# A change to a kernel

A Trainium2 kernel in raw Bass. Each change is traced through the code before it is run; then its result is given, and at the end why.

## The inputs

From the reference program:

~~~python
D_MODEL = 1024
BATCH = 1
SEQ = 256
DEPTH = 2
GRID_W = 64
CTX_LEN = 256
N_EVEN = (DEPTH + 1) // 2
N_ODD = DEPTH // 2
MIX_WIDTH = D_MODEL
DA_HEADS = 4
DA_DK = 64
DA_DV = 2 * DA_DK
MLA_HEADS = 4
MLA_NOPE = 128
MLA_ROPE = 64
MLA_V = 128
MLA_Q_LORA = 256
MLA_KV_LORA = 128
EV_IN = 3 * DA_HEADS * 2 * DA_DK + MLA_Q_LORA + MLA_KV_LORA + MLA_ROPE
NA_HEADS = 16
NA_DH = 64
NA_KH = 8
NA_KW = 16
D_FF = -(-8 * D_MODEL // (3 * 256)) * 256
ROPE_THETA = 10000.0
Q_BLOCK = 128
EPS = 1e-6
NEG_INF = -1e30
CHUNK = 64
PE_DIM = 256
M_HEADS = 4
M_DK = 256
M_DV = 256
M_QK = M_HEADS * M_DK
M_V = M_HEADS * M_DV
CONV_K = 4
R_HEADS = 4
R_DK = 256
R_DV = 512
R_QK = R_HEADS * R_DK
R_V = R_HEADS * R_DV
ROPE_BASE = 10000.0
D_FF_2 = 4 * D_MODEL
IN_SIZES = (M_QK, M_QK, M_V, M_V, M_HEADS, M_HEADS, R_QK, R_QK, R_V, R_V, D_MODEL, D_MODEL)
N_IN = M_QK * 2 + M_V * 2 + M_HEADS * 2 + R_QK * 2 + R_V * 2 + D_MODEL * 2
F_GATE_OFFSET = M_QK * 2 + M_V * 2 + M_HEADS
def setup_inputs(seed=0):
    out = dict(first_inputs(seed))
    for name, value in second_inputs(seed + 1).items():
        if name != "x":
            out[name + "_2"] = value
    return out
def setup_inputs(seed=0):
    import zlib
    import numpy as np
    out = dict(_drawn_inputs(seed))
    spreads = {}
    factors = {'da_q_g': 5.784,
     'da_k_g': 5.042,
     'da_lq1': 200.0,
     'da_lk1': 3.212,
     'da_lq2': 3.305,
     'mla_q_a_g': 8.0,
     'mla_kv_a_g': 5.48,
     'mla_q_g': 8.0,
     'mla_k_g': 8.0,
     'mla_kr_g': 8.0,
     'na_q_g': 8.0,
     'na_k_g': 8.0,
     'na_rpb': 5.832,
     'conv_b_2': 8.0,
     'm_norm_g_2': 3.234,
     'r_norm_g_2': 3.182,
     'b_ff2_2': 3.392,
     'norm3_g_2': 21.02,
     'b_ff1_2': 3.148}
    for name, (base, spread) in spreads.items():
        noise = np.random.default_rng([zlib.crc32(name.encode()), seed]).standard_normal(out[name].shape)
        drawn = base * np.exp(spread * noise) if base else spread * noise
        out[name] = __import__('jax').numpy.asarray(drawn.astype(out[name].dtype))
    for name, factor in factors.items():
        out[name] = (out[name] * factor).astype(out[name].dtype)
    return out
~~~

## The kernel

This version passes the check below. Parts that the changes do not touch are left out, as marked.

~~~python
from contextlib import ExitStack
import numpy as np
import concourse.bass as bass
from concourse import mybir
ALU = mybir.AluOpType
ACT = mybir.ActivationFunctionType
F32 = mybir.dt.float32
F32R = mybir.dt.float32r
AX_X = mybir.AxisListType.X
P = 128
D = 1024
KD = D // P
# ... lines 13 to 35 left out
HI_RING = 3
AHEAD = HI_RING - 1
# ... lines 38 to 44 left out
def spans(items):
    at, out = 0, {}
    for name, n in items:
        out[name] = (at, at + n)
        at += n
    return out, at
# ... lines 51 to 80 left out
class Event:
    def __init__(self, sem, name, plan):
        self.sem, self.name, self.plan, self.count = sem, name, plan, 0
    def now(self, *step, by=1):
        self.count += by
        self.plan[(self.name, step)] = self.count
        return self.sem, by
    def after(self, *step):
        return self.sem, self.plan.get((self.name, step), 1)
    def alias(self, *step):
        self.plan[(self.name, step)] = self.count
# ... lines 92 to 122 left out
def build_program(nc, plan, ins, out):
    x_d, ctx_d, chunks_d, cols_d, rows_d, tabs_d, modb_d, rel_d, brows_d, bgate_d, wgate_d, nrows_d, pT_d = ins
    ctx = ExitStack()
    with ctx:
        def sb(name, shape):
            return ctx.enter_context(nc.sbuf_tensor(name, shape, F32))
        def ev(name):
            return Event(ctx.enter_context(nc.semaphore(name)), name, plan)
# ... lines 131 to 137 left out
        def place(name, n, dt=F32, at=None):
            start = cursor[0] if at is None else at
            if at is None:
# ... lines 141 to 150 left out
        X = place("X", 4 * D)[0][:, :].rearrange("p (t d) -> p t d", t=4)
        xn_, xn_at = place("xn", 4 * D)
        xnr_, _ = place("xn_r", 4 * D, F32R, xn_at)
        G = place("G", 4096)[0]
        SCR = place("SCR", 2048)[0]
# ... lines 156 to 167 left out
        stat = place("stat", 216)[0]
# ... lines 169 to 187 left out
        xn = xn_[:, :].rearrange("p (t d) -> p t d", t=4)
# ... lines 189 to 191 left out
        v = {"z": z0, "y4": xn}
# ... lines 193 to 200 left out
        probs = {"da": free_a[:, 0:3072].rearrange("p (b i k) -> p b i k", b=3, i=2),
                 "mla": free_a[:, 0:2048].rearrange("p (b i k) -> p b i k", b=4, i=1),
                 "na": SCR[:, 0:2048].rearrange("p (b i k) -> p b i k", b=4, i=1)}
        mix4 = free_a[:, 3072:4096].rearrange("p (b k) -> p b k", b=2)
        probsT = {"da": SCR[:, 0:1024], "mla": free_a[:, 3072:4096], "na": X[:, 2, :]}
# ... lines 206 to 221 left out
        mv = free_a[:, 2048:4096].rearrange("p (t c) -> p t c", t=2)
        mo = free_b[:, 2048:4096].rearrange("p (t c) -> p t c", t=2)
        gm, gr = X[:, 2:4, :], xn[:, 2:4, :]
        hm = [xn[:, t, :] for t in range(2)]
# ... lines 226 to 228 left out
        merged = SCR[:, :].rearrange("p (t c) -> p t c", t=2)
# ... lines 230 to 233 left out
        tab_in, x_in, rel_in, wgate_in = ev("tab_in"), ev("x_in"), [ev("rel_in0"), ev("rel_in1")], ev("wgate_in")
# ... lines 235 to 240 left out
        vec_chain, act_chain = ev("vec_chain"), ev("act_chain")
# ... lines 242 to 247 left out
        cond_ready, mod_rows, mod_turned = ev("cond_ready"), ev("mod_rows"), ev("mod_turned")
# ... lines 249 to 268 left out
        def copy_plan():
# ... lines 270 to 274 left out
            for l, tiles in ((0, 4), (1, 4)):
                add(("mix", l), 8, tiles, parts(hT[4]), kind=("mod", 0))
# ... lines 277 to 303 left out
        def _(pe):
# ... lines 305 to 311 left out
            def take_raw(st, l):
                c = state["c"]
                state["c"] += 1
                plan.setdefault(("first chunk", st, l), c)
                pe.wait_ge(*w_in[c % RING].after(c))
                return c, ring[:, c % RING, :].rearrange("p (k n) -> p k n", k=KC)
            def take_chunk(st, l, k_tiles=KC):
                c = state["c"]
                state["c"] += 1
                plan.setdefault(("first chunk", st, l), c)
# ... lines 322 to 327 left out
            def ends(mm, c, st, l, j, g=0):
                mm.then_inc(*projected.now(st, l, j, g))
                plan[("last chunk", st, l, j)] = c
# ... lines 331 to 337 left out
            def project_tok(st, l, n, k_tiles, lhs, groups=1, freed=stored, n0=0, biased=False, need=None):
                for j in range(n0, n0 + n):
                    if biased:
                        plan[("bias", state["c"])] = state["b"]
                        state["b"] += 1
                    for kg in range(-(-k_tiles // KC)):
# ... lines 344 to 346 left out
                        for g in range(groups):
# ... lines 348 to 357 left out
                            elif g == groups - 1:
                                mm.then_inc(*projected.now(("chunk", c)))
                        used(c)
            def project_feat(st, l, n, rhs, groups=1, freed=stored, n0=0, need=None):
                for j in range(n0, n0 + n):
                    for kg in range(2):
# ... lines 364 to 366 left out
                        for g in range(groups):
# ... lines 368 to 379 left out
                            elif g == groups - 1:
                                mm.then_inc(*projected.now(("chunk", c)))
# ... lines 382 to 403 left out
            def norm(key, tiles):
                turn(key, KD, tiles, lambda b, t: xn[:, t, b * P:(b + 1) * P], ready=lambda t: normed.after(key, t))
                return copied(key)
# ... lines 407 to 455 left out
            def modulation(l, part):
                if l == 0:
                    pe.wait_ge(*cond_ready.after())
                cond = small[:, 0:16].rearrange("p (k c) -> p k c", c=2)
                def turn_rows(j):
                    if (l, j) == (0, 0):
                        pe.wait_ge(*tab_in.after())
                    pe.wait_ge(*mod_rows.after(l, j))
                    for s in range(4):
                        at = 8 * j + 2 * s
                        mm = pe.transpose(PS[:, 4, at:at + 2], SCR[0:2, (j % 4) * 512 + s * P:(j % 4) * 512 + s * P + P],
                                          ident[0:2, 0:2])
                    mm.then_inc(*mod_turned.now(l, j))
                j0 = sum(MOD_PARTS[l][:part])
                claim(4)
                for j in range(j0, j0 + MOD_PARTS[l][part]):
                    claim(j % 4)
                    for kg in range(2):
                        c, w = take_raw("mod", l)
                        for kt in range(4):
                            mm = pe.matmul(PS[0:2, j % 4, :], cond[:, 4 * kg + kt, :], w[:, kt, :],
                                           start=kg == 0 and kt == 0, stop=kg == 1 and kt == 3)
                        mm.then_inc(*projected.now("mod", l, j, kg))
                        used(c)
                    reader[j % 4] = mod_rows.after(l, j)
                    if j > j0:
                        turn_rows(j - 1)
                turn_rows(j)
                reader[4] = mod_stored.after(l, part)
# ... lines 485 to 492 left out
            def even_attention():
                gates(0)
                modulation(1, 0)
# ... lines 496 to 501 left out
                modulation(1, 1)
# ... lines 503 to 507 left out
                for st, first, k_tiles, width in (("uq", 0, 2, 384), ("ukv", 2, 1, 512)):
                    c, w = take_chunk(st, 0, 1)
                    for t in range(4):
                        pair = t % 2
                        claim(2 * pair, 2 * pair + 1)
                        for half in range(2):
                            for kt in range(k_tiles):
                                at = kt * 2 * width + half * width
                                mm = product(PS[:, 2 * pair + half, 0:width], tokens(cT)(first + kt, t),
                                             [a[:, 0, at:at + width] for a in w], kt == 0, kt == k_tiles - 1)
# ... lines 518 to 520 left out
                modulation(1, 2)
# ... lines 522 to 528 left out
                modulation(1, 3)
            def swiglu(l, tiles):
                g = tiles // 2
                need = norm(("ffn", l), tiles)
# ... lines 533 to 539 left out
            modulation(0, 0)
            need = norm(("mix", 0), 4)
            project_tok("ev_in", 0, 4, KD, tokens(hT[4]), 2, need=need)
            even_attention()
            turn("y0", KD, 4, lambda b, t: xn[:, t, b * P:(b + 1) * P], ready=lambda t: y_ready.after("ev", 0))
            project_tok("w_out", 0, 2, KD, tokens(hT[4]), 2, need=copied("y0"))
            swiglu(0, 4)
            need = norm(("mix", 1), 4)
# ... lines 548 to 558 left out
            def scores_pair(l, kind, h, qkT):
                b = 4 if kind == "m" else 4 + h % 2
                claim(b)
                for s in range(2):
                    cols = slice(0, 256) if s == 0 else slice(256, 384)
                    for j in range(2):
                        mm = pe.matmul(PS[:, b, cols], qkT[:, 8 + 2 * h + j, s * P:(s + 1) * P],
# ... lines 566 to 573 left out
            def values_pair(l, kind, h, val, dv):
                pe.wait_ge(*probs_ready.after(kind, l, h))
                pb = SCR[:, 384 * (h % 2):384 * (h % 2) + 384]
# ... lines 577 to 588 left out
            for l in range(2):
                lhs = tokens(hT[2])
                pe.wait_ge(*norm(("n1", l), 2)(1))
# ... lines 592 to 594 left out
                for gate in range(2):
                    for kt in range(KD):
                        at = (l * KD + kt) * 8 + 4 * gate
                        mm = product(PS[0:4, 4, gate * 256:gate * 256 + 256], (wgh[:, at:at + 4], wgl[:, at:at + 4]),
# ... lines 599 to 610 left out
                project_tok("mv", l, 2, KD, lhs, biased=True)
# ... lines 612 to 614 left out
                for h in range(R_H):
                    scores_pair(l, "m", h, mqkT)
                    project_tok("rv", l, 1, KD, lhs, n0=h, biased=True)
                    if h >= 1:
                        values_pair(l, "m", h - 1, mv, 256)
                project_tok("rg", l, 1, KD, lhs, biased=True)
                values_pair(l, "m", R_H - 1, mv, 256)
# ... lines 622 to 636 left out
                need = norm(("n2", l), 2)
                for part in range(2):
                    project_feat("ff1", l, 4, hT[2], freed=ff_acted, n0=4 * part, need=need)
                    need = None
                    for nb in range(2):
                        if part == 1:
                            plan[("bias", state["c"])] = state["b"]
                            state["b"] += 1
                        for kg in range(4):
# ... lines 646 to 658 left out
                            else:
                                mm.then_inc(*projected.now(("chunk", c)))
                            used(c)
                need = norm(("n3", l), 2)
                project_tok("pe_g", l, 2, KD, lhs, freed=tok_acted, need=need)
                pe.wait_ge(*pT_ready.after(l))
                c, w = take_chunk("w_pe", l, 2)
                for j in range(2):
                    claim(2 * j, 2 * j + 1)
                    for t in range(2):
                        for kt in range(2):
                            at = kt * 256 + t * P
                            mm = product(PS[:, 2 * j + t, :], [a[:, at:at + P] for a in pT2],
                                         [a[:, kt, j * 512:(j + 1) * 512] for a in w], kt == 0, kt == 1)
                    ends(mm, c, "w_pe", l, j)
                    reader[2 * j] = reader[2 * j + 1] = stored.after("w_pe", l, j, 0)
                used(c)
            plan["split chunks"] = split
        @block.sync
        def _(sp):
            def first(st, l):
                return plan.get(("first chunk", st, l), -9)
            sp.dma_start(colt[:, :], cols_d).then_inc(*cols_in.now(by=16))
            sp.dma_start(ring[:, 0, :], chunks_d[0]).then_inc(*w_in[0].now(0, by=16))
            sp.dma_start(tabt[:, :], tabs_d).then_inc(*tab_in.now(by=16))
            sp.dma_start(rowt[:, :], rows_d.partition_broadcast(P)).then_inc(*tab_in.now(by=16))
# ... lines 685 to 691 stand in the diff
                    sp.dma_start(bgate[:, :, :], bgate_d).then_inc(*wgate_in.now(by=16))
                if c >= RING:
                    sp.wait_ge(*projected.after("used", c - RING))
                if c == first("w_out", 1) + AHEAD:
                    for part in range(2):
                        if part == 0:
                            sp.wait_ge(*projected.after("od_kv", 1, 3, 1))
                        else:
                            sp.wait_ge(*turned.after("nak", 7))
                            sp.wait_ge(*copied_v.after("nak", 6))
                            sp.wait_ge(*copied_s.after("nak", 7))
                        heads = slice(part * 8, part * 8 + 8)
                        for t in range(TX):
                            for half in range(2):
                                row0 = NA_KH - 1 - (2 * t + half)
                                src = rel_d[:, heads, row0:row0 + NA_ROWS, :].rearrange("q h i c -> q h (i c)")
                                sp.dma_start(v["rel"][part][64 * half:64 * half + 64, t], src
                                             ).then_inc(*rel_in[part].now(by=16))
                for l in range(2):
                    if c == first("mqk", l) + RING:
                        sp.wait_ge(*(x_ready.after("ffn_out", 1) if l == 0 else x_ready.after("w_pe", 0)))
# ... lines 713 to 717 left out
                if ("bias", c - 2) in plan:
                    b = plan[("bias", c - 2)]
# ... lines 720 to 724 left out
            sp.dma_start(out, xn[:, 0:2, :]).then_inc(*out_done.now(by=16))
            sp.wait_ge(out_done.sem, out_done.count)
        @block.gpsimd
        def _(pool):
# ... lines 729 to 736 left out
            for c in plan["split chunks"]:
                if c == plan.get(("first chunk", "uq", 0)):
                    diagonals(0)
                if c == plan.get(("first chunk", "w_out", 1)):
# ... lines 741 to 745 left out
        def _(act):
            def link(ins, e=act_chain, *key):
                ins.then_inc(*e.now(*key))
                act.wait_ge(e.sem, e.count)
            chunks_left = list(plan["split chunks"])
            def split_to(c):
                while c is not None and chunks_left and chunks_left[0] <= c:
                    n = chunks_left.pop(0)
                    act.wait_ge(*w_in[n % RING].after(n))
                    if n >= HI_RING:
                        act.wait_ge(*projected.after("used", n - HI_RING))
                    act.activation(w_hi[:, n % HI_RING, :], ring[:, n % RING, :], ACT.Copy).then_inc(*hi_ready.now(n))
            def split_for(st, l, j):
                c = plan.get(("last chunk", st, l, j))
                split_to(c if c is None else c + AHEAD)
            def copy_turned(key):
                nb, tiles, width, dst, kind = copies[key]
                for b in range(nb):
                    src = PS[0:width, 4 + b % 4, 0:tiles * P]
                    if kind == "plain":
                        if b % 2:
                            act.wait_ge(*turned.after(key, b))
                            act.activation(dst(b), src, ACT.Copy).then_inc(*copied_s.now(key, b))
                    elif kind == "parts":
                        act.wait_ge(*turned.after(key, b))
                        act.activation(dst(b)[0], src, ACT.Copy).then_inc(*copied_s.now(key, b))
                    elif kind[0] == "gain":
                        act.wait_ge(*turned.after(key, b))
                        act.activation(dst(b)[0], src, ACT.Copy, scale=gain_of(key, b)).then_inc(*copied_s.now(key, b))
                    else:
                        act.wait_ge(*shifted.after(key, b))
                        act.activation(dst(b)[0], SCR[:, 512 * (b % 4):512 * (b % 4) + tiles * P],
                                       ACT.Copy).then_inc(*copied_s.now(key, b))
            def norm(key, tiles, st=None, l=None, j0=0):
                for half in range(2):
                    if st:
                        split_for(st, l, j0 + half)
                    for t in range(tiles):
                        if st:
                            act.wait_ge(*x_ready.after(st, l, j0 + half, t // 2, t % 2))
                        cols = slice(512 * half, 512 * half + 512)
                        at = 12 * half + t
                        link(act.activation(SCR[:, 0:512], X[:, t, cols], ACT.Square, accum_out=stat[:, at:at + 1]))
                        if half == 1:
                            link(act.activation(stat[:, 4 + t:5 + t], stat[:, 12 + t:13 + t], ACT.Sqrt,
                                                bias=stat[:, 16 + t:17 + t], scale=1.0 / D), root_ready, key, t)
# ... lines 792 to 798 stand in the diff
                link(act.activation(stat[:, 64:64 + n], stat[:, 0:n], ACT.Sqrt, bias=eps, scale=1.0 / d),
                     root_ready, key)
            def attend(ph):
                us = units[ph]
                probT = probsT[ph].rearrange("p (b k) -> p b k", b=2)
                def exps(u):
                    d = us[u]
                    s, _, _, slot = attention_banks(ph, u)
                    act.wait_ge(*max_ready.after(ph, u))
                    for i in range(len(d["scores"])):
                        k = 2 * (u % 4) + i
                        ins = act.activation(probs[ph][:, slot, i, 0:d["nk"]], PS[:, s + i, 0:d["nk"]], ACT.Exp,
                                             bias=stat[:, 192 + k:193 + k], scale=d["scale"],
                                             accum_out=stat[:, 200 + k:201 + k])
                    ins.then_inc(*exp_ready.now(ph, u))
                def copy_probs(u):
                    act.wait_ge(*probs_turned.after(ph, u))
                    act.activation(probT[:, u % 2, 0:us[u]["nk"]], PS[:, attention_banks(ph, u)[1], 0:us[u]["nk"]],
                                   ACT.Copy).then_inc(*probsT_ready.now(ph, u))
                exps(0)
                exps(1)
# ... lines 820 to 827 left out
                                   ACT.Copy).then_inc(*acted.now("gates", l, n))
            def modulation(l, j0, n):
                for j in range(j0, j0 + n):
                    act.wait_ge(*projected.after("mod", l, j, 1))
                    if j >= 4:
                        act.wait_ge(*mod_turned.after(l, j - 4))
                    act.activation(SCR[0:2, (j % 4) * 512:(j % 4) * 512 + 512], PS[0:2, j % 4, :],
                                   ACT.Copy).then_inc(*mod_rows.now(l, j))
            def swiglu(l, tiles):
                norm(("ffn", l), tiles, "w_out", l)
                for j in range(11):
                    for g in range(tiles // 2):
                        pair = (j * (tiles // 2) + g) % 2
                        split_for("ffn_in", l, j)
                        act.wait_ge(*projected.after("ffn_in", l, j, g))
                        if j * (tiles // 2) + g >= 2:
                            jj, gg = divmod(j * (tiles // 2) + g - 2, tiles // 2)
                            act.wait_ge(*stored.after("hidden", l, jj, gg))
                        act.activation(SCR[:, pair * 512:pair * 512 + 512], PS[:, 2 * pair, :],
                                       ACT.Silu).then_inc(*unit_acted.now("ffn_in", l, j, g))
            act.wait_ge(*cols_in.after())
# ... lines 849 to 859 stand in the diff
            modulation(1, 0, 3)
            copy_turned("daq")
            copy_turned("dak")
            attend("da")
            root("cq", 4, 256)
            root("ckv", 4, 128)
            modulation(1, 3, 2)
            root("kr", 4, 64)
            modulation(1, 5, 2)
            split_for("ukv", 0, 3)
            copy_turned("mlac")
            root("mlaq", 16, 192)
            modulation(1, 7, 2)
            root("mlak", 16, 128)
            modulation(1, 9, 1)
            copy_turned("qn")
            copy_turned("qr")
            copy_turned("kn")
            attend("mla")
            split_to(plan.get(("first chunk", "w_out", 0), -AHEAD) + AHEAD - 1)
            root("dao", 16, 128)
            modulation(1, 10, 2)
            copy_turned("y0")
            swiglu(0, 4)
            norm(("mix", 1), 4, "ffn_out", 0, 4)
            split_for("od_q", 1, 1)
            root("naq", 32, 64)
            split_for("od_kv", 1, 1)
            root("nak", 64, 64)
            split_for("od_kv", 1, 3)
            gates(1)
            copy_turned("naq")
            copy_turned("nak")
            attend("na")
            swiglu(1, 2)
            def in_place(st, l, n, buf, func, n0=0):
                for j in range(n0, n0 + n):
                    split_for(st, l, j)
# ... lines 898 to 900 left out
            for l in range(2):
                norm(("n1", l), 2, *(("ffn_out", 1) if l == 0 else ("w_pe", 0)))
                act.wait_ge(*gate_abs.after(l))
                link(act.activation(gt[:, 2, :], gt[:, 2, :], ACT.Exp, scale=-1.0))
                link(act.activation(gt[:, 2, :], gt[:, 2, :], ACT.Ln, bias=small[0:4, 60:61], scale=1.0), gate_act, l)
                def silu(j):
                    act.wait_ge(*qk_ready.after("mqk", l, j, 0))
                    act.activation(mqkT[:, 4 * j:4 * j + 4, :], mqkT[:, 4 * j:4 * j + 4, :],
                                   ACT.Silu).then_inc(*qk_ready_act.now("m", l, j))
                for j in range(4):
                    conv_in = conv_ins[j % 2]
                    split_for("mqk", l, j)
                    act.wait_ge(*projected.after("mqk", l, j, 0))
                    act.wait_ge(*(qk_ready.after("mqk", l, j - 2, 0) if j >= 2 else const_ready.after("pad", l)))
                    for s in range(4):
                        ins = act.activation(conv_in[:, s, 3:259],
                                             PS[:, 2 * (j % 2) + s // 2, (s % 2) * 256:(s % 2) * 256 + 256], ACT.Identity,
                                             bias=col("b_mqk")[:, l * 16 + j * 4 + s:l * 16 + j * 4 + s + 1])
                    link(ins, unit_acted, "mqk", l, j, 0)
                    for s in range(4):
                        ch = j * 4 + s
                        ins = act.activation(mqkT[:, ch, :], conv_in[:, s, 0:256], ACT.Identity,
                                             bias=col("conv_b")[:, l * 16 + ch:l * 16 + ch + 1],
                                             scale=col("conv_w")[:, l * 64 + ch:l * 64 + ch + 1])
# ... lines 925 to 930 stand in the diff
                act.activation(small[:, 24:32], PS[:, 5, 0:8], ACT.Copy).then_inc(*gate_cols.now(l))
                in_place("mo", l, 2, mo, ACT.Sigmoid)
                rope_in = SCR[:, 0:1024].rearrange("p (s t) -> p s t", s=4)
                for j in range(4):
                    split_for("rqk", l, j)
                    act.wait_ge(*projected.after("rqk", l, j, 0))
                    act.wait_ge(*(qk_ready.after("rqk", l, j - 1, 0) if j else qk_ready.after("mqk", l, 3, 0)))
                    for s in range(4):
                        ins = act.activation(rope_in[:, s, :],
                                             PS[:, 2 * (j % 2) + s // 2, (s % 2) * 256:(s % 2) * 256 + 256], ACT.Identity,
                                             bias=col("b_rqk")[:, l * 16 + j * 4 + s:l * 16 + j * 4 + s + 1])
                    ins.then_inc(*unit_acted.now("rqk", l, j, 0))
                def root_of(k):
                    act.wait_ge(*sums_ready.after(k, l))
                    view = stat[:, 128:144].rearrange("p (n s) -> p n s", s=2)
                    link(act.activation(stat[:, 144:152], view[:, :, 1], ACT.Sqrt, bias=eps, scale=1.0), root_ready, k, l)
                for h in range(R_H):
                    if h:
                        split_for("rv", l, h - 1)
                    act.wait_ge(*exp_arg.after(l, h))
                    e = SCR[:, 768 + 384 * (h % 2):1152 + 384 * (h % 2)]
# ... lines 952 to 957 left out
                copy_turned(("ym", l))
                root_of("hr")
                split_for("w_bm", l, 1)
                copy_turned(("yr", l))
                split_for("w_br", l, 1)
                copy_turned(("mg", l))
                norm(("n2", l), 2, "w_out2", l)
                for j in range(8):
                    pair = j % 2
                    split_for("ff1", l, j)
# ... lines 968 to 970 left out
                    for s in range(4):
                        ins = act.activation(SCR[:, 1024 * pair + 256 * s:1024 * pair + 256 * s + 256],
# ... lines 973 to 975 left out
                norm(("n3", l), 2, "ff2", l)
                for j in range(2):
                    split_for("pe_g", l, j)
# ... lines 979 to 981 left out
            norm("out", 2, "w_pe", 1)
        @block.vector
        def _(dve):
            def link(ins, e=vec_chain, *key):
                ins.then_inc(*e.now(*key))
                dve.wait_ge(e.sem, e.count)
            def copy_turned(key):
                nb, tiles, width, dst, kind = copies[key]
                def shift(b):
                    dve.wait_ge(*turned.after(key, b))
                    k, m = kind[1], modc[key[1]]
                    for i in range(tiles // 2):
                        at = 512 * (b % 4) + 256 * i
                        ins = dve.tensor_scalar(SCR[:, at:at + 256], PS[:, 4 + b % 4, 256 * i:256 * i + 256],
                                                m[:, (k + 1) * 8 + b, i:i + 1], m[:, k * 8 + b, i:i + 1],
                                                ALU.mult, ALU.add)
                    ins.then_inc(*shifted.now(key, b))
                for b in range(nb):
                    src = PS[0:width, 4 + b % 4, 0:tiles * P]
                    if kind == "plain":
                        if b % 2 == 0:
                            dve.wait_ge(*turned.after(key, b))
                            dve.tensor_copy(dst(b), src).then_inc(*copied_v.now(key, b))
                        continue
                    if kind[0] == "mod":
                        if b == 0:
                            shift(0)
                        if b + 1 < nb:
                            shift(b + 1)
                    dve.wait_ge(*copied_s.after(key, b))
                    hi, lo = dst(b)
                    if kind == "parts":
                        ins = dve.tensor_tensor(lo, src, hi.bitcast(F32), ALU.subtract)
                    elif kind[0] == "gain":
                        ins = dve.scalar_tensor_tensor(lo, src, gain_of(key, b), hi.bitcast(F32), ALU.mult, ALU.subtract)
                    else:
                        ins = dve.tensor_tensor(lo, SCR[:, 512 * (b % 4):512 * (b % 4) + tiles * P], hi.bitcast(F32),
                                                ALU.subtract)
                    ins.then_inc(*copied_v.now(key, b))
            def split(pair, src):
                link(dve.tensor_copy(pair[0], src))
                return dve.tensor_tensor(pair[1], src, pair[0].bitcast(F32), ALU.subtract)
            def norm(key, tiles):
                for t in range(tiles):
                    dve.wait_ge(*root_ready.after(key, t))
# ... lines 1027 to 1033 stand in the diff
                    a = a.unsqueeze(1)
                return a.to_broadcast(shape)
            def group_rms(key, x4, sq, gains):
                _, t, g, d = x4.shape
                n = t * g
                sq4 = sq[:, 0:n * d].rearrange("p (t g d) -> p t g d", t=t, g=g)
                link(dve.tensor_tensor(sq4, x4, x4, ALU.mult))
                link(dve.tensor_reduce(stat[:, 0:n], sq[:, 0:n * d].rearrange("p (n d) -> p n d", d=d), AX_X, ALU.add),
                     sums_ready, key)
                dve.wait_ge(*root_ready.after(key))
                link(dve.reciprocal(stat[:, 128:128 + n], stat[:, 64:64 + n]))
                r4 = stat[:, 128:128 + n].rearrange("p (t g) -> p t g", t=t).unsqueeze(3).to_broadcast([P, t, g, d])
                link(dve.tensor_tensor(x4, x4, r4, ALU.mult))
                for lo, hi, gain in gains:
                    part = x4[:, :, lo:hi, :]
                    link(dve.tensor_tensor(part, part, bc(gain, [P, t, hi - lo, d]), ALU.mult))
            def rope(x5, t, tmp):
                g = x5.shape[1]
                cos = bc(tab("cos").rearrange("p (t r j) -> p t r j", t=2, r=2)[:, t], [P, g, 2, 16])
                sin = bc(tab("sin").rearrange("p (t r j) -> p t r j", t=2, r=2)[:, t], [P, g, 2, 16])
                a, b, c, d = (tmp[:, i * g * 32:(i + 1) * g * 32].rearrange("p (g r j) -> p g r j", g=g, r=2)
# ... lines 1055 to 1064 left out
            def attend(ph):
                us = units[ph]
                def maxes(u):
# ... lines 1068 to 1075 left out
                    m = stat[:, 208:208 + n]
                    link(dve.tensor_reduce(m, PS[:, s:s + n, 0:d["nk"]], AX_X, ALU.max))
                    o = 192 + 2 * (u % 4)
                    link(dve.tensor_scalar(stat[:, o:o + n], m, -d["scale"], None, ALU.mult), max_ready, ph, u)
                def norms(u):
                    if ph == "mla":
                        return
                    o, r, nk = 200 + 2 * (u % 4), stat[:, 212 + u % 4:213 + u % 4], us[u]["nk"]
                    slot = attention_banks(ph, u)[3]
                    dve.wait_ge(*exp_ready.after(ph, u))
                    if ph == "na":
                        link(dve.reciprocal(r, stat[:, o:o + 1]))
                        dve.tensor_scalar(diag[:, u % 2, :], ident, r, None, ALU.mult).then_inc(*probs_ready.now(ph, u))
                        return
                    link(dve.reciprocal(r, stat[:, o + 1:o + 2]))
                    link(dve.scalar_tensor_tensor(r, stat[:, o:o + 1], neg_lam, r, ALU.mult, ALU.mult))
# ... lines 1092 to 1094 left out
                def outs(u):
# ... lines 1096 to 1101 left out
                    o, r = 200 + 2 * (u % 4), stat[:, 212 + u % 4:213 + u % 4]
                    dve.wait_ge(*exp_ready.after(ph, u))
                    link(dve.reciprocal(r, stat[:, o:o + 1]))
# ... lines 1105 to 1117 left out
            def modulation(l, part):
                if l == 0:
                    dve.wait_ge(*modb_in.after())
                j0 = sum(MOD_PARTS[l][:part])
                n = MOD_PARTS[l][part]
                dve.wait_ge(*mod_turned.after(l, j0 + n - 1))
                m = modc[l][:, 4 * j0:4 * (j0 + n), :]
                bias = mod_bias[:, l, 4 * j0:4 * (j0 + n)].unsqueeze(2).to_broadcast([P, 4 * n, 2])
                link(dve.tensor_tensor(m, PS[:, 4, 8 * j0:8 * (j0 + n)].rearrange("p (k c) -> p k c", c=2), bias, ALU.add),
                     mod_stored, l, part)
                if part + 1 < len(MOD_PARTS[l]):
                    return
                for kind, name in ((1, "mix_g"), (4, "ffn_g")):
                    m = modc[l][:, kind * 8:kind * 8 + 8, :]
                    g = col(name)[:, l * 8:l * 8 + 8].unsqueeze(2).to_broadcast([P, 8, 2])
                    link(dve.scalar_tensor_tensor(m, m, 1.0, g, ALU.add, ALU.mult),
                         *((mod_ready, l) if kind == 4 else (vec_chain,)))
            def gated_add(st, l, j, g, pair, gate_of, xs):
                tmp = SCR[:, 1024:2048].rearrange("p (t n) -> p t n", t=2)
# ... lines 1137 to 1144 left out
            def residual(st, l, n, groups, gates, n0=0):
                for j in range(n0, n0 + n):
                    for g in range(groups):
                        pair = (j * groups + g) % 2
                        cols = slice((j % 2) * 512, (j % 2) * 512 + 512)
                        dve.wait_ge(*projected.after(st, l, j, g))
                        gated_add(st, l, j, g, pair, [gates[g][:, cols]] * 2, X[:, 2 * g:2 * g + 2, cols])
# ... lines 1152 to 1158 left out
            def swiglu(l, tiles):
                g_n = tiles // 2
                norm(("ffn", l), tiles)
                n0 = 0
                for part, n in enumerate(FF_PARTS[l]):
                    for j in range(n0, n0 + n):
                        for g in range(g_n):
                            pair = (j * g_n + g) % 2
                            dve.wait_ge(*unit_acted.after("ffn_in", l, j, g))
                            s = SCR[:, pair * 512:pair * 512 + 512]
                            link(dve.tensor_tensor(s, s, PS[:, 2 * pair + 1, :], ALU.mult), stored, "ffn_in", l, j, g)
                            k = 2 * (j - n0)
                            split([a[:, k:k + 2, g * 256:(g + 1) * 256] for a in ffT[l]],
                                  s.rearrange("p (s t) -> p s t", s=2)).then_inc(*stored.now("hidden", l, j, g))
                    n0 += n
                    residual("ffn_out", l, 2, g_n, [gate(l, 5, g) for g in range(g_n)], 2 * part)
            def add_mask(part):
                dve.wait_ge(*rel_in[part].after())
                rel = v["rel"][part].rearrange("p t h (i c) -> p (t h i) c", i=NA_ROWS)
                link(dve.tensor_tensor(rel, rel, bc(tab("na_mask"), [P, rel.shape[1], GRID_W]), ALU.add))
            dve.memset(small[:, 60:61], 1.0)
            link(dve.memset(eps, EPS), const_ready)
            dve.wait_ge(*cols_in.after())
            dve.wait_ge(*tab_in.after())
            link(dve.tensor_tensor(SCR[:, 0:128], row("lq"), row("lk"), ALU.mult))
            link(dve.tensor_reduce(small[:, 18:20], SCR[:, 0:128].rearrange("p (a d) -> p a d", a=2), AX_X, ALU.add),
                 lam_logit)
# ... lines 1186 to 1193 stand in the diff
            group_rms("da", qk, squares, [(0, 8, row("da_q_g")), (8, 16, row("da_k_g"))])
            for t in range(TX):
                rope(halves(qk[:, t]), t, squares)
            link(dve.memset(small[:, 16:17], 0.0), pre_turn, "da")
            modulation(1, 0)
            copy_turned("daq")
            copy_turned("dak")
            attend("da")
            group_rms("cq", z0[:, :, 1536:1792].unsqueeze(2), squares, [(0, 1, row("mla_q_a_g"))])
            group_rms("ckv", z0[:, :, 1792:1920].unsqueeze(2), squares, [(0, 1, row("mla_kv_a_g"))])
            kr = z0[:, :, 1920:1984].unsqueeze(2)
            group_rms("kr", kr, squares, [(0, 1, row("mla_kr_g"))])
            for t in range(TX):
                rope(halves(kr[:, t]), t, squares)
            link(dve.memset(small[:, 16:17], 0.0), pre_turn, "mla_c")
            modulation(1, 1)
            copy_turned("mlac")
            copy_turned("mlakr")
            for st, dst, w in (("uq", q_l0, 384), ("ukv", v["kv"], 512)):
                for t in range(4):
                    dve.wait_ge(*projected.after(st, 0, t, 0))
# ... lines 1215 to 1224 left out
            modulation(1, 2)
            for k in ("qn", "qr", "kn"):
                copy_turned(k)
            attend("mla")
            dve.wait_ge(y_out.sem, y_out.count)
            yd = xn[:, :, 0:512].rearrange("p t (g d) -> p t g d", g=4)
            group_rms("dao", yd, squares, [(0, 4, row("da_out_g"))])
            link(dve.tensor_scalar(xn[:, :, 0:512], xn[:, :, 0:512], 1.0 - LAM_INIT, None, ALU.mult), y_ready, "ev", 0)
            modulation(1, 3)
            copy_turned("y0")
# ... lines 1235 to 1237 left out
            norm(("mix", 1), 4)
# ... lines 1239 to 1247 left out
            copy_turned("naq")
            copy_turned("nak")
# ... lines 1250 to 1266 left out
            def layer_norms(l, key, h_buf, width, gain, gate_buf):
                link(dve.memset(small[:, 16:17], 0.0), sums_ready, key, l)
                dve.wait_ge(*root_ready.after(key, l))
                link(dve.reciprocal(stat[:, 152:160], stat[:, 144:152]))
                for t in range(2):
                    for h in range(R_H):
                        i = t * R_H + h
                        s = h_buf[t][:, h * width:(h + 1) * width]
                        ins = dve.tensor_scalar(s, s, stat[:, 128 + 2 * i:129 + 2 * i], stat[:, 152 + i:153 + i],
# ... lines 1276 to 1288 left out
            for l in range(2):
                norm(("n1", l), 2)
# ... lines 1291 to 1316 left out
                biased("mv", l, 2, wide(mv))
                biased("mo", l, 2, wide(mo))
                cosT, sinT = (bc(tab(n), [P, 2, 256]) for n in ("cosT", "sinT"))
                rope_in = SCR[:, 0:1024].rearrange("p (h s t) -> p h s t", h=2, s=2)
                tmp = SCR[:, 1024:2048].rearrange("p (a h t) -> p a h t", a=2, h=2)
# ... lines 1322 to 1336 left out
                def head_stats(key, h, h_buf, width):
                    for t in range(2):
                        i = t * R_H + h
                        link(dve.bn_stats(stat[:, 160 + 6 * t:166 + 6 * t], h_buf[t][:, h * width:(h + 1) * width]))
                        link(dve.bn_aggr(stat[:, 128 + 2 * i:130 + 2 * i], stat[:, 160 + 6 * t:166 + 6 * t]))
# ... lines 1342 to 1359 left out
                def arg(h):
                    dve.wait_ge(*u_bc.after(l, h))
                    e = SCR[:, 768 + 384 * (h % 2):1152 + 384 * (h % 2)]
# ... lines 1363 to 1366 left out
                for h in range(R_H):
# ... lines 1368 to 1370 left out
                    link(dve.scalar_tensor_tensor(SCR[:, 384 * (h % 2):384 * (h % 2) + 384], PS[:, 4, 0:384],
                                                  QK_SCALE, SCR[:, 768 + 384 * (h % 2):1152 + 384 * (h % 2)],
# ... lines 1373 to 1380 left out
                for h in range(R_H):
                    dve.wait_ge(*scored.after("r", l, h))
                    link(dve.scalar_tensor_tensor(SCR[:, 384 * (h % 2):384 * (h % 2) + 384], PS[:, 4 + h % 2, 0:384],
# ... lines 1384 to 1392 left out
                copy_turned(("ym", l))
                layer_norms(l, "hr", hr, 512, G[:, 1024:3072], rg)
                for j in range(2):
# ... lines 1396 to 1398 left out
                    cols = slice(j * 512, (j + 1) * 512)
                    dve.tensor_tensor(merged[:, :, cols], pair_view(j), gm[:, :, cols],
                                      ALU.mult).then_inc(*stored.now("w_bm", l, j, 0))
                copy_turned(("yr", l))
                for j in range(2):
                    dve.wait_ge(*projected.after("w_br", l, j, 0))
                    cols = slice(j * 512, (j + 1) * 512)
                    link(dve.tensor_tensor(gr[:, :, cols], pair_view(j), gr[:, :, cols], ALU.mult))
                    link(dve.tensor_tensor(merged[:, :, cols], merged[:, :, cols], gr[:, :, cols], ALU.add),
                         stored, "w_br", l, j, 0)
                copy_turned(("mg", l))
                for j in range(2):
                    dve.wait_ge(*projected.after("w_out2", l, j, 0))
                    xs = X[:, 0:2, j * 512:(j + 1) * 512]
# ... lines 1413 to 1416 left out
                norm(("n2", l), 2)
                for j in range(8):
                    dve.wait_ge(*ff_acted.after("ff1", l, j, 0))
                    s = SCR[:, 1024 * (j % 2):1024 * (j % 2) + 1024]
# ... lines 1421 to 1424 left out
                t2 = SCR[:, 1024:2048].rearrange("p (t n) -> p t n", t=2)
                for j in range(2):
                    biased("ff2", l, 1, lambda j: t2, j, 4)
                    dve.wait_ge(stored.sem, stored.count)
                    xs = X[:, 0:2, j * 512:(j + 1) * 512]
# ... lines 1430 to 1433 left out
                norm(("n3", l), 2)
                for j in range(2):
                    dve.wait_ge(*projected.after("w_pe", l, j, 0))
                    cols = slice(j * 512, (j + 1) * 512)
                    gated_add("w_pe", l, j, 0, j, [gm[:, t, cols] for t in range(2)], X[:, 0:2, cols])
            norm("out", 2)
            dve.wait_ge(normed.sem, normed.count)
            link(dve.tensor_tensor(xn[:, 0:2, :], xn[:, 0:2, :], bc(G[:, 3072:4096], [P, 2, D]), ALU.mult),
# ... lines 1442 to 1458 left out
def lay_out(i):
# ... lines 1460 to 1487 left out
    cols = [np.stack([i["c"][0], i["c_ctx"]]).reshape(2, KD, P).transpose(2, 1, 0).reshape(P, -1)]
    cols += [feature_cols(i[k]) for k in ("norm_mix_g", "norm_ffn_g", "norm1_g_2", "norm2_g_2", "norm3_g_2")]
    b_in = i["b_in_2"]
    cols += [feature_cols(b_in[:, 0:2048]), feature_cols(b_in[:, 4104:6152]), feature_cols(i["conv_w_2"]),
# ... lines 1492 to 1501 left out
    arrays = [tiles(i["x"]), tiles(i["ctx"]), np.concatenate(chunks), np.concatenate(cols, 1),
# ... lines 1503 to 1506 left out
NAMES = ["x", "ctx", "chunks", "cols", "rows", "tabs", "modb", "rel", "brows", "bgate", "wgate", "nrows", "pT"]
def kernel(**inputs):
# ... lines 1509 to 1511 left out
    plan = {}
    for _ in range(2):
# ... lines 1514 to 1516 left out
        build_program(nc, plan, ins, out.rearrange("b (t p) d -> p (b t) d", p=P))
    r = run_bass_kernel_spmd(nc, [{n + "_in": a for n, a in zip(NAMES, arrays)}], core_ids=[0])
    return r.results[0]["out"]
~~~

## The check

Each version is built for the chip and then run in the instruction-level simulator with its race detector on. The run must end, and the outputs must be finite and agree with the reference within bounds. A version can fail by a data race, a semaphore race, a deadlock, NaN or inf, wrong values, a read of memory that it has not written, or a refusal by the build. The simulator fills memory that was never written with NaN and refuses most reads of bytes that still belong to an earlier tile. The race detector takes semaphore waits and drains, with what follows from them, as order. Queue order serves between TensorE's matmuls and transposes, except in the row-tile case below; on another engine it does not order a compute instruction's write after an earlier compute instruction's read, whatever the distance. It also counts as data races, when nothing orders them, two engines on one PSUM bank and 32-partition quadrant, reads included; two matmuls from different row tiles of one tiling mode into one bank and quadrant; and two Pool instructions in which different Q7 cores both read or both write the same 16 partitions, the cores being counted from each operand's start partition. A wait on an engine's compute instruction covers its earlier compute instructions. Most reads of SBUF or PSUM bytes last written under another tensor's name are refused, padding included.

## Change 1, to the kernel above

~~~diff
--- before.py
+++ after.py
@@ -685,7 +685,7 @@
             sp.dma_start(mod_bias, modb_d).then_inc(*modb_in.now(by=16))
             n_bias = 0
             for c in range(1, n_chunks):
-                if c == 4:
+                if c == 8:
                     sp.dma_start(X[:, 0:2, :], x_d).then_inc(*x_in.now(by=16))
                     sp.dma_start(X[:, 2:4, :], ctx_d).then_inc(*x_in.now(by=16))
                     sp.dma_start(wgate[:, :], wgate_d).then_inc(*wgate_in.now(by=16))
@@ -792,7 +792,7 @@
                     if half == 0:
                         link(act.activation(stat[:, 16:16 + tiles], stat[:, 0:tiles], ACT.Identity, bias=eps,
                                             scale=1.0 / D))
-                if key != "out":
+                if key not in ("out", ("mix", 0)):
                     copy_turned(key)
             def root(key, n, d):
                 act.wait_ge(*sums_ready.after(key))
@@ -849,11 +849,13 @@
             act.activation(small[:, 0:16], col("cond"), ACT.Silu).then_inc(*cond_ready.now())
             act.wait_ge(*lam_logit.after())
             act.activation(small[:, 20:22], small[:, 18:20], ACT.Exp).then_inc(*lam_exp.now())
-            modulation(0, 0, 12)
+            modulation(0, 0, 9)
             act.wait_ge(*const_ready.after())
-            split_to(plan.get(("first chunk", "ev_in", 0), -AHEAD) + AHEAD - 1)
             act.wait_ge(*x_in.after())
             norm(("mix", 0), 4)
+            modulation(0, 9, 3)
+            split_to(plan.get(("first chunk", "ev_in", 0), -AHEAD) + AHEAD - 1)
+            copy_turned(("mix", 0))
             split_for("ev_in", 0, 3)
             gates(0)
             root("da", 64, 64)
@@ -925,6 +927,7 @@
                     ins.then_inc(*tap_ready.now(l, j))
                     if j:
                         silu(j - 1)
+                split_for("mv", l, 0)
                 silu(3)
                 act.wait_ge(*gate_turned.after(l))
                 act.activation(small[:, 32:40], PS[:, 5, 8:16], ACT.Exp, scale=-1.0)
@@ -1027,7 +1030,7 @@
                     link(dve.reciprocal(stat[:, 8 + t:9 + t], stat[:, 4 + t:5 + t]))
                     dve.tensor_scalar(xn[:, t, :], X[:, t, :], stat[:, 8 + t:9 + t], None,
                                       ALU.mult).then_inc(*normed.now(key, t))
-                if key != "out":
+                if key not in ("out", ("mix", 0)):
                     copy_turned(key)
             def bc(a, shape):
                 while len(a.shape) < len(shape):
@@ -1186,8 +1189,9 @@
             dve.wait_ge(*lam_exp.after())
             link(dve.tensor_tensor(small[:, 22:23], small[:, 21:22], small[:, 20:21], ALU.subtract))
             link(dve.tensor_scalar(neg_lam, small[:, 22:23], -LAM_INIT, None, ALU.add))
+            norm(("mix", 0), 4)
             modulation(0, 0)
-            norm(("mix", 0), 4)
+            copy_turned(("mix", 0))
             store("ev_in", 0, 4, 2, lambda j, g: z0[:, 2 * g:2 * g + 2, j * 512:min(j * 512 + 512, EV_IN)])
             dve.wait_ge(stored.sem, stored.count)
             qk = z0[:, :, 0:1024].rearrange("p t (g d) -> p t g d", d=64)
~~~

### Trace

1. Hunks in order:
   - SP: the X, ctx, wgate and bgate loads move from c == 4 to c == 8 (`x_in`, `wgate_in`).
   - ACT norm: `copy_turned` is skipped for `("mix", 0)`.
   - ACT start: `modulation(0, 0, 12)` becomes 9 rows, then the norm (SCR[:, 0:512], stat), then rows 9 to 11, `split_to`, `copy_turned`.
   - ACT second half: `split_for("mv", l, 0)` before `silu(3)` (w_hi, `hi_ready`).
   - DVE norm: `copy_turned` is skipped for the same key.
   - DVE start: the norm goes before `modulation(0, 0)`, and `copy_turned` after it.

2. Does the SP move starve ACT? Each row j takes two chunks, so rows 0 to 8 use chunks 0 to 17. The x loads are issued at c = 8, before that trip's ring wait. Earlier trips wait only on uses of chunks below 8, which need rows 0 to 3 at most. ACT serves those rows before `act.wait_ge(*x_in.after())`, so the loads are issued without needing the norm.

3. Can the three engines block each other at the start? DVE's norm waits on `root_ready`, which ACT's norm gives without needing any DVE result in the printed lines. ACT then does rows 9, 10 and 11, with waits on `mod_turned` 5, 6 and 7. PE finishes `turn_rows(11)`, DVE's `modulation(0, 0)` waits for it, and the copies follow. PE's `claim` for row 9 needs `mod_rows` 5, and `turn_rows(9)` needs `mod_rows` 9, which comes after the norm. No cycle shows here.

4. SCR slots. ACT writes row j to `SCR[0:2, (j % 4) * 512 : ... + 512]`. Row 8 goes to slot 0, columns 0 to 511, after a wait on `mod_turned` of row 4. Row 8 is read by `turn_rows(8)`, which PE issues in trip j = 9 (`if j > j0: turn_rows(j - 1)`), after the matmuls on chunks 18 and 19. ACT's next SCR write is now the norm's first `act.activation(SCR[:, 0:512], X[:, t, cols], ACT.Square, ...)`, which covers partitions 0 and 1 of the same columns. Is anything between them tied to `turn_rows(8)`?

5. The waits between row 8 and that Square are these:
   - `const_ready` is an early DVE memset.
   - `x_in` counts two DMAs issued at c = 8. It follows only uses of chunks below 8.
   - The norm is called with `st` None, so it takes no `x_ready` wait.
   
   The last `mod_turned` seen is row 4. None of these covers PE's trip j = 9. The Trainium skill's architecture page says engines run in parallel and meet only through semaphores, so ACT's write and PE's read are unordered.

6. What ordered them before the change? `split_to` stood ahead of the norm. The mod chunks are 0 to 23, so ev_in starts at 24. If the w_hi stream includes chunk 25 (HI_RING 3), its split waits for use of chunk 22, in trip j = 11. PE issues `turn_rows(8)` in trip 9 and `turn_rows(9)` in trip 10, both ahead of that, and a wait on PE covers its earlier instructions. Chunk 24's wait on use of 21 already covers `turn_rows(8)`. The diff puts `split_to` after the norm, so that cover is gone.

7. Timing of the overlap: `mod_rows` of row 8 lets PE read, but PE first needs chunks 18 and 19 and their matmuls. x was requested ahead of chunk 8, so ACT can overwrite row 8 sooner. The values would then be squares of X, with wrong modulation entries as a consequence. The missing order exists on any schedule.

8. Rows 9 to 11 use slots 1 to 3, which the Square does not touch. The later DVE `shift` writes to SCR follow `turned`, which PE issues after every row turn, so they are ordered.

9. DVE's early norm writes xn from X after `root_ready`; ACT had waited `x_in`, so X has landed. PE's turn waits on `normed`. That part holds.

10. `split_for("mv", l, 0)` adds waits on use of a chunk up to `last - 1`, the first mv chunk if there are two. Whether PE reaches it without `silu(3)` depends on lines 599 to 610, which are left out. It lies much later than step 5's fault in any case.

11. Forecast: the unordered pair, ACT's Square into SCR[0:2, 0:512] against PE's `turn_rows(8)` read, comes first and is certain on every schedule. The race detector should report it ahead of any value comparison.

Verdict before the run: it fails with a data race (chance of passing: 4 in 100).

### Result

The version failed with a data race.

~~~text
RaceCondition: Single-core race (core 0)
WRITE(SCR_60) without proper synchronization with prior op WRITE(SCR_60) which is Activation instruction #11, but this WRITE is only synchronized with Activation instructions through #9.
Prior Instruction I-16180 : ACT Activation wait:S[mod_turned]>=5 out=[dt.float32@SCR_60_set:[[2048, 2], [1, 512]]] in=[dt.float32@PS_set:[[4096, 2], [1, 512]], 0, 1, 0] func=ActivationFunctionType.Copy  update:S[mod_rows]++1
Current Instruction I-16183 : ACT Activation wait:S[x_in]>=32 out=[dt.float32@SCR_60_set:[[2048, 128], [1, 512]], dt.float32@stat_69_set:[[216, 128], [1, 1]]] in=[dt.float32@X_56_set:[[4096, 128], [1, 512]], 0, 1, 0] func=ActivationFunctionType.Square  update:S[act_chain]++1
~~~

## Trying a fix

Steps 4 to 6 found this. Activation #11 is row 8's copy, #9 row 6's, and I-16183 the first Square; mod_turned>=5 covers only row 4. Steps 5 and 7 name PE's read; the message names ACT's own two writes. Waiting for row 8's turn orders both.

~~~diff
--- before.py
+++ after.py
@@ -851,4 +851,5 @@
             act.activation(small[:, 20:22], small[:, 18:20], ACT.Exp).then_inc(*lam_exp.now())
             modulation(0, 0, 9)
+            act.wait_ge(*mod_turned.after(0, 8))
             act.wait_ge(*const_ready.after())
             act.wait_ge(*x_in.after())
~~~

The wait becomes mod_turned>=9, so row 8's copy and PE's read both precede the Square. PE reaches turn_rows(8) in trip 9, whose bank needs only mod_rows of row 5, so no cycle with the norm appears. Rows 9 to 11 keep slots 1 to 3, and DVE's shifts follow mod_turned of row 11. The remaining risk is the early split_for("mv", l, 0), which likely waits on an mv chunk behind left-out PE lines. Chance of passing: 84 in 100.

The patched version passed the check.

The run confirms that ordering the Square behind row 8's turn removes the race, and that the added `split_for` runs with it; the patched version was not run on a chip. It cures the fault and gives up the norm's overlap with PE's matmuls on chunks 18 and 19. "`mod_turned>=5` covers only row 4" is false: five turns are rows 0 to 4. The message's #9, row 6, is covered because row 8's copy waits for trip 8's matmuls, and PE issued `turn_rows(6)` ahead of them, in trip 7. The forecast's `split_for` doubt guessed at left-out lines.

## Why change 1 failed

To the race detector, ACT's queue order does not order its second write after its first: the message supplies that rule. Before the change, rows 9 to 11 and `split_to` both stood ahead of the norm. Row 10's `projected` wait and the split of chunk 24 each waited on PE's matmuls of trip 10, which follow row 8's turn. The change moved both behind the norm.

Wrong modulation values would be possible on a chip: ACT is a strict FIFO, so the reported pair alone may be harmless, but PE may read row 8 after Square has overwritten it.

The trace in hindsight. Steps 4 and 5 decided it. Step 6 is incomplete: it names only `split_to` as the old order, but row 10's `projected` wait gave the same order, so keeping rows 9 to 11 ahead of the norm would have kept it even with `split_to` moved. Step 11 is false in "ACT's Square into SCR[0:2, 0:512] against PE's `turn_rows(8)` read, comes first": the message pairs the Square with ACT's own earlier write. The trace overlooked that same-engine pair, though the same missing order underlies both, and the PE read is a real race too. Step 10 rested on left-out lines; the patched version keeps that `split_for`, so its doubt about a hang is settled for the simulator. Step 3's finding of no cycle is likewise borne out there, but its "without needing any DVE result in the printed lines" is false: the norm's Identity takes `bias=eps`, which DVE's memset writes and `const_ready` covers.

To carry over. When a block with semaphore waits moves past a write to shared scratch, list every earlier write and read of those bytes that the waits had ordered, the same engine's own writes included.
